# Start-up reordering: half-unit load and split of the first weight unit, two-part load of the end token rows, earlier constants, and a new first-strip matmul order

A Trainium2 kernel in raw Bass, reviewed for correctness before it was run.

## The reference

~~~python
import jax, jax.numpy as jnp
from jax import lax
import numpy as np
D_MODEL = 2048
BATCH = 1
SEQ = 256
DEPTH = 1
DEC_BATCH = 8
DEC_SEQ = 1
PAST_LEN = 2048
PAGE_SIZE = 128
N_META = 16
N_HEADS = 8
DK = D_MODEL // 16
DV = D_MODEL // N_HEADS
D_CONV = D_MODEL
CONV_W = 3
D_FF = 11 * D_MODEL // 4
CHUNK = 128
EPS = 1e-6
D_IN_PROJ = 4 * D_CONV + 2 * N_HEADS * DK + 3 * N_HEADS * DV + 2 * N_HEADS
kernel_name = 'hybrid_shortconv_mlstm_decoder_step'
def rmsnorm(x, g):
    xf = x.astype(jnp.float32)
    y = xf * lax.rsqrt(jnp.mean(xf * xf, axis=-1, keepdims=True) + EPS)
    return (y * g.astype(jnp.float32)).astype(x.dtype)
def causal_dwconv(u, buf, w):
    t = u.shape[1]
    full = jnp.concatenate([buf.astype(u.dtype), u], axis=1)
    y = full[:, 0:t] * w[0]
    for j in range(1, CONV_W):
        y = y + full[:, j:j + t] * w[j]
    return y, full[:, t:]
def mlstm_chunk(state, inp):
    c_prev, n_prev, m_prev = state
    q, k, v, ig, lf = inp
    l = q.shape[2]
    b = jnp.cumsum(lf, axis=-1)
    causal = jnp.tril(jnp.ones((l, l), dtype=bool))
    dmat = jnp.where(causal, b[..., :, None] - b[..., None, :] + ig[..., None, :], -jnp.inf)
    m_t = jnp.maximum(b + m_prev[..., None], jnp.max(dmat, axis=-1))
    w_ts = jnp.exp(dmat - m_t[..., None])
    s = jnp.einsum('bhtd,bhsd->bhts', q, k) * w_ts
    decay = jnp.exp(b + m_prev[..., None] - m_t)
    num = decay[..., None] * jnp.einsum('bhtd,bhdv->bhtv', q, c_prev) + jnp.einsum('bhts,bhsv->bhtv', s, v)
    den = decay * jnp.einsum('bhtd,bhd->bht', q, n_prev) + jnp.sum(s, axis=-1)
    h = num / jnp.maximum(jnp.abs(den), jnp.exp(-m_t))[..., None]
    m_last = m_t[..., -1]
    g = jnp.exp(b[..., -1:] - b + ig - m_last[..., None])
    carry = jnp.exp(b[..., -1] + m_prev - m_last)
    c_new = carry[..., None, None] * c_prev + jnp.einsum('bhs,bhsd,bhsv->bhdv', g, k, v)
    n_new = carry[..., None] * n_prev + jnp.einsum('bhs,bhsd->bhd', g, k)
    return (c_new, n_new, m_last), h
def mlstm_sequence(q, k, v, ig, lf, state, first):
    state, h_first = mlstm_chunk(state, (q[:, :, :first], k[:, :, :first], v[:, :, :first],
                                         ig[:, :, :first], lf[:, :, :first]))
    rest = q.shape[2] - first
    if rest == 0:
        return h_first, state
    nc = rest // CHUNK
    def to_chunks(a):
        a = a[:, :, first:]
        a = a.reshape(a.shape[0], a.shape[1], nc, CHUNK, *a.shape[3:])
        return jnp.moveaxis(a, 2, 0)
    state, h_rest = lax.scan(mlstm_chunk, state, tuple(to_chunks(a) for a in (q, k, v, ig, lf)))
    h_rest = jnp.moveaxis(h_rest, 0, 2)
    h_rest = h_rest.reshape(h_rest.shape[0], h_rest.shape[1], rest, DV)
    return jnp.concatenate([h_first, h_rest], axis=2), state
def block(x, c0, n0, m0, sc0, fc0, first, norm1_g, w_in, b_if, w_shortconv, w_out,
          norm2_g, w_up, w_ffconv, w_down):
    bsz, t, _ = x.shape
    h = rmsnorm(x, norm1_g)
    z = h @ w_in
    sizes = (D_CONV, D_CONV, D_CONV, N_HEADS * DK, N_HEADS * DK, N_HEADS * DV,
             N_HEADS * DV, 2 * N_HEADS, D_CONV, N_HEADS * DV)
    u, cg, bg, q, k, v, o, gif, g_a, g_b = jnp.split(z, np.cumsum(sizes)[:-1].tolist(), axis=-1)
    conv_out, sc = causal_dwconv(cg * u, sc0, w_shortconv)
    a_out = bg * conv_out
    def to_heads(a, d):
        return a.reshape(bsz, t, N_HEADS, d).transpose(0, 2, 1, 3).astype(jnp.float32)
    qh = to_heads(q, DK)
    kh = to_heads(k, DK) * (DK ** -0.5)
    vh = to_heads(v, DV)
    gif = (gif + b_if).astype(jnp.float32).transpose(0, 2, 1)
    ig = gif[:, :N_HEADS]
    lf = jax.nn.log_sigmoid(gif[:, N_HEADS:])
    state0 = (c0.astype(jnp.float32), n0.astype(jnp.float32), m0.astype(jnp.float32))
    hb, (c, n, m) = mlstm_sequence(qh, kh, vh, ig, lf, state0, first)
    hb = hb.transpose(0, 2, 1, 3).reshape(bsz, t, N_HEADS * DV).astype(x.dtype)
    b_out = jax.nn.sigmoid(o) * hb
    mix = jax.nn.sigmoid(g_a) * a_out + jax.nn.sigmoid(g_b) * b_out
    x = x + mix @ w_out
    h2 = rmsnorm(x, norm2_g)
    up, fc = causal_dwconv(h2 @ w_up, fc0, w_ffconv)
    x = x + (jax.nn.silu(up[..., D_FF:]) * up[..., :D_FF]) @ w_down
    return x, c, n, m, sc, fc
def setup_inputs(seed: int = 0) -> dict:
    key = jax.random.key(seed)
    ks = jax.random.split(key, 20)
    def nrm(k, shape, scale):
        return jax.random.normal(k, shape, jnp.float32) * scale
    return {
        'x_prompt': nrm(ks[0], (BATCH, SEQ, D_MODEL), 1.0),
        'x_sample': nrm(ks[1], (DEC_BATCH, DEC_SEQ, D_MODEL), 1.0),
        'state_mlstm_C': nrm(ks[2], (DEPTH, DEC_BATCH, N_HEADS, DK, DV), DK ** -0.5),
        'state_mlstm_n': nrm(ks[3], (DEPTH, DEC_BATCH, N_HEADS, DK), DK ** -0.5),
        'state_mlstm_m': nrm(ks[4], (DEPTH, DEC_BATCH, N_HEADS), 1.0),
        'state_shortconv': nrm(ks[5], (DEPTH, DEC_BATCH, CONV_W - 1, D_CONV), 0.5),
        'state_ffnconv': nrm(ks[6], (DEPTH, DEC_BATCH, CONV_W - 1, 2 * D_FF), 0.5),
        'meta_tokens': nrm(ks[7], (N_META, D_MODEL), 1.0),
        'norm1_g': 1.0 + nrm(ks[8], (DEPTH, D_MODEL), 0.02),
        'w_in': nrm(ks[9], (DEPTH, D_MODEL, D_IN_PROJ), D_MODEL ** -0.5),
        'b_if': jnp.concatenate([nrm(ks[10], (DEPTH, N_HEADS), 0.1),
                                 3.0 + nrm(ks[11], (DEPTH, N_HEADS), 0.5)], axis=-1),
        'w_shortconv': nrm(ks[12], (DEPTH, CONV_W, D_CONV), CONV_W ** -0.5),
        'w_out': nrm(ks[13], (DEPTH, D_MODEL, D_MODEL), D_MODEL ** -0.5),
        'norm2_g': 1.0 + nrm(ks[14], (DEPTH, D_MODEL), 0.02),
        'w_up': nrm(ks[15], (DEPTH, D_MODEL, 2 * D_FF), D_MODEL ** -0.5),
        'w_ffconv': nrm(ks[16], (DEPTH, CONV_W, 2 * D_FF), CONV_W ** -0.5),
        'w_down': nrm(ks[17], (DEPTH, D_FF, D_MODEL), D_FF ** -0.5),
        'norm_f_g': 1.0 + nrm(ks[18], (D_MODEL,), 0.02),
    }
def reference(x_prompt, x_sample, state_mlstm_C, state_mlstm_n, state_mlstm_m, state_shortconv,
              state_ffnconv, meta_tokens, norm1_g, w_in, b_if, w_shortconv, w_out, norm2_g,
              w_up, w_ffconv, w_down, norm_f_g):
    bsz = x_prompt.shape[0]
    meta = jnp.broadcast_to(meta_tokens.astype(x_prompt.dtype)[None], (bsz, N_META, D_MODEL))
    xp = jnp.concatenate([meta, x_prompt], axis=1)
    xs = x_sample
    pc, pn, pm, psc, pfc = [], [], [], [], []
    sc_l, sn_l, sm_l, ssc_l, sfc_l = [], [], [], [], []
    for l in range(DEPTH):
        xp, c, n, m, sc, fc = block(
            xp,
            jnp.zeros((bsz, N_HEADS, DK, DV), jnp.float32),
            jnp.zeros((bsz, N_HEADS, DK), jnp.float32),
            jnp.zeros((bsz, N_HEADS), jnp.float32),
            jnp.zeros((bsz, CONV_W - 1, D_CONV), xp.dtype),
            jnp.zeros((bsz, CONV_W - 1, 2 * D_FF), xp.dtype),
            N_META, norm1_g[l], w_in[l], b_if[l], w_shortconv[l], w_out[l],
            norm2_g[l], w_up[l], w_ffconv[l], w_down[l])
        pc.append(c); pn.append(n); pm.append(m); psc.append(sc); pfc.append(fc)
        xs, c, n, m, sc, fc = block(
            xs, state_mlstm_C[l], state_mlstm_n[l], state_mlstm_m[l], state_shortconv[l],
            state_ffnconv[l], xs.shape[1], norm1_g[l], w_in[l], b_if[l], w_shortconv[l],
            w_out[l], norm2_g[l], w_up[l], w_ffconv[l], w_down[l])
        sc_l.append(c); sn_l.append(n); sm_l.append(m); ssc_l.append(sc); sfc_l.append(fc)
    y_prompt = rmsnorm(xp, norm_f_g)[:, N_META:]
    y_sample = rmsnorm(xs, norm_f_g)
    return (y_prompt, y_sample,
            jnp.stack(pc), jnp.stack(pn), jnp.stack(pm), jnp.stack(psc), jnp.stack(pfc),
            jnp.stack(sc_l), jnp.stack(sn_l), jnp.stack(sm_l), jnp.stack(ssc_l), jnp.stack(sfc_l))
_drawn_inputs = setup_inputs
def setup_inputs(seed=0):
    import zlib
    import numpy as np
    out = dict(_drawn_inputs(seed))
    spreads = {}
    factors = {'norm2_g': 2.904, 'norm_f_g': 2.826}
    for name, (base, spread) in spreads.items():
        noise = np.random.default_rng([zlib.crc32(name.encode()), seed]).standard_normal(out[name].shape)
        drawn = base * np.exp(spread * noise) if base else spread * noise
        out[name] = __import__('jax').numpy.asarray(drawn.astype(out[name].dtype))
    for name, factor in factors.items():
        out[name] = (out[name] * factor).astype(out[name].dtype)
    return out
~~~

## The kernel before

This version passed the check below.

Parts that the change does not touch are left out, as marked.

~~~python
import numpy as np
import concourse.bass as bass
from concourse import mybir
from contextlib import ExitStack
def hybrid_decoder_step(nc, ins, outs, scratch_rows, scratch_v, scratch_q):
    f32, f32r = mybir.dt.float32, mybir.dt.float32r
    ALU, ACT = mybir.AluOpType, mybir.ActivationFunctionType
    (x_prompt, x_sample, state_C, state_n, state_m, state_sconv, state_fconv, meta, norm1_g,
     w_in, b_if, w_sconv, w_out, norm2_g, w_up, w_fconv, w_down, norm_f_g) = ins
    (y_prompt, y_sample, p_C, p_n, p_m, p_sconv, p_fconv,
     s_C, s_n, s_m, s_sconv, s_fconv) = outs
    P = 128
    D = w_in.shape[1]
    NMETA = meta.shape[0]
    SEQ = x_prompt.shape[1]
    NS = x_sample.shape[0]
    H = state_C.shape[2]
    DK, DV = state_C.shape[3], state_C.shape[4]
    DFF = w_down.shape[1]
    EPS = 1e-6
    KSCALE = DK ** -0.5
    KT = D // P
    FT = DFF // P
    TP = NMETA + SEQ
    NT = TP + NS
    CW = w_sconv.shape[1]
    C0 = NMETA - 2 * (CW - 1)
    M0 = NMETA - (CW - 1)
    NCU = NT - C0
    NM = NT - M0
    PM = TP - M0
    NF = NT - NMETA
    T2 = TP - 2 * P
    TL = NT - 2 * P
    NLAST = CW - 1 + NS
    OU, OC, OB = 0, D, 2 * D
    OQ = 3 * D
    OK = OQ + H * DK
    OV = OK + H * DK
    OO = OV + H * DV
    OIF = OO + H * DV
    OGA = OIF + 2 * H
    OGB = OGA + D
    GS = P // NS
    JG = DK // GS
    QC = DV + 8
    PB = 6 * KT + CW * 2 * FT + 8
    KU = 8
    RING = 4
    HST = 5
    PST = 6
    CH = 2
    FC = FT // CH
    DOWN_UNITS = ((0, 8), (8, 8), (16, FC - 16))
    HEAD_U = 32
    U_B = H * HEAD_U
    U_C = U_B + 2 * KT
    U_CH = 4 * FC + 3 * KT
    S_B = U_B // 2
    S_C = S_B + KT
    S_CH = 2 * FC + KT
    U_END = U_C + CH * U_CH
    R_EM, R_ES, R_DEC, R_W, RW = PM, 2 * PM, 2 * PM + NS, 2 * PM + 2 * NS, 2 * PM + 3 * NS
# ... lines 64 to 66 left out
    WG = W2 + T2
    WN = WG + 3
    Q2P, Q3P, Q4P = 32, 64, 96
    TK = Q3P + T2
    GF = 32
    Q = 32
    NQ = P // Q
    FR = NS * (CW - 1) * 2 * FT
    WR = CW * 2 * FT
    whole = WR // Q * Q
    FB = (2 * FT + Q - 1) // Q
    LAST = 16 * (4 * NQ + 2)
    GR = GF + H
    GL = 2 * GF
    GM = GL + GR
    ctx = ExitStack()
    with ctx:
        def sb(name, shape, dt=f32):
            return ctx.enter_context(nc.sbuf_tensor(name, shape, dt))
        def sem(name):
            return ctx.enter_context(nc.semaphore(name))
# ... lines 88 to 112 left out
        REGION = (nc.sbuf_usable_end - base - 64) // 32 * 32
# ... lines 114 to 249 left out
        yt = at("yt", [P, 2, D])
        cursor[0] = FC * NF * 4
        ys = at("ys", [P, P])
        xs = at("xs", [P, KT, NS])
        cursor[0] = cursor_co
        uo = at("uo", [P, NLAST, FB, Q])
        bank = [ctx.enter_context(nc.psum_tensor(f"strip{i}", [P, 512], f32)) for i in range(RING)]
        aux = [ctx.enter_context(nc.psum_tensor(f"aux{i}", [P, 512], f32)) for i in range(4)]
        unit_landed = [sem(f"unit_landed{i}") for i in range(RING)]
        hi_done = sem("hi_done")
        lo_done = sem("lo_done")
        unit_used = sem("unit_used")
        evacuated = sem("evacuated")
        norm_in, params_in, states_in, gates_in = sem("norm_in"), sem("params_in"), sem("states_in"), sem("gates_in")
        x_in = [sem(f"x_in{q}") for q in range(4)]
        ends_in = sem("ends_in")
        half_hi, first_lo, mp_done, bias_done = sem("half_hi"), sem("first_lo"), sem("mp_done"), sem("bias_done")
        fconv_in, f_ready = sem("fconv_in"), sem("f_ready")
        const_done = sem("const_done")
        norm_turned, params_turned, copied = sem("norm_turned"), sem("params_turned"), sem("copied")
        x_turned, x_copied, x_kept, xh_done, xl_done = (
            sem("x_turned"), sem("x_copied"), sem("x_kept"), sem("xh_done"), sem("xl_done"))
        gw_split, gz_done, scale_done, msq_clear, bias_in = (
            sem("gw_split"), sem("gz_done"), sem("scale_done"), sem("msq_clear"), sem("bias_in"))
        ssq_done, ms_done, rms_done, rtok_done, diag_done = (
            sem("ssq_done"), sem("ms_done"), sem("rms_done"), sem("rtok_done"), sem("diag_done"))
# ... lines 276 to 319 left out
        def _(sp):
# ... lines 321 to 324 left out
            def load_x(q):
                for j, a, b, src in x_t:
                    c = slice(q * D // 4, (q + 1) * D // 4)
                    sp.dma_start(x_tok[a:b, j, c], src[:, c]).then_inc(x_in[q], 16)
            def load(u, slot, src, kk):
                sp.wait_ge(lo_done, u + 1)
                sp.dma_start(w_raw[:, slot, 0:kk * P].rearrange("p (k n) -> p k n", k=kk),
                             src).then_inc(unit_landed[slot], 16)
            w_in_v = w_in[0].rearrange("(k p) n -> p k n", p=P)
            w_out_v = w_out[0].rearrange("(k p) n -> p k n", p=P)
# ... lines 335 to 341 left out
                    load_strip(n * HEAD_U + 2 * s, 2 * s, w_in_v, c)
            def first_front():
                def first_unit(s, h, c):
                    load(2 * s + h, 2 * s + h, w_in_v[:, h * KU:(h + 1) * KU, c:c + P], KU)
                def third_unit(slot, c, h, done, value):
                    sp.wait_ge(done, value)
                    sp.dma_start(w_raw[:, slot, :].rearrange("p (k n) -> p k n", k=KU),
                                 w_in_v[:, h * KU:(h + 1) * KU, c:c + P]).then_inc(unit_landed[slot], 16)
                load_x(0)
                first_unit(0, 0, OQ)
                load_x(1)
                first_unit(1, 0, OK)
                load_x(2)
                first_unit(0, 1, OQ)
                load_x(3)
                first_unit(1, 1, OK)
                sp.dma_start(gw[:, :, :], w_in[0].rearrange("(k p) n -> p k n", p=P)[:, :, OIF:OIF + 2 * H])\
                 .then_inc(gates_in, 16)
                third_unit(0, OV, 0, first_lo, 1)
# ... lines 361 to 363 left out
                sp.dma_start(var_rows[3 * KT:6 * KT, :], w_sconv[0].rearrange("c (j p) -> (c j) p", p=P))\
                 .then_inc(params_in, 16)
                sp.wait_ge(const_done, 6)
                sp.dma_start(sc_rows[:, :, :], state_sconv[0].rearrange("b t (j p) -> (b t j) p", p=P)
                            .rearrange("(h r) p -> r h p", h=2)).then_inc(states_in, 16)
                sp.dma_start(n_rows[:, :], state_n[0].rearrange("b h k -> (b h) k")).then_inc(states_in, 16)
                sp.dma_start(m_rows[:, :], state_m[0]).then_inc(states_in, 16)
                for c in range(2):
                    sp.dma_start(b_row[:, c * GF:c * GF + H], b_if[:, c * H:(c + 1) * H]).then_inc(bias_in, 16)
                third_unit(2, OV + P, 0, first_lo, 2)
                third_unit(1, OV, 1, lo_done, RING + 2)
# ... lines 375 to 398 left out
                            load(i * 12 + (u1 + 3 * q + h), (3 * q + h) % RING,
                                 w_down_v[:, c * FC + k:c * FC + k + kk, bass.ds(i * (4 * P) + q * P, P)], kk)
            for i, c in enumerate((slice(0, P), slice(P, D // 2), slice(D // 2, D))):
                sp.wait_ge(y_done, i + 1)
                sp.dma_start(y_prompt[0, 0:P, c], yt[:, 0, c]).then_inc(stored, 16)
            sp.wait_ge(y_done, 4)
            sp.dma_start(y_sample[:, 0, :].rearrange("b (m c) -> m b c", c=P), ys[:, :]).then_inc(stored, 16)
        @block.gpsimd
        def _(g):
            g.memset(ident[:, :], 0.0).then_inc(const_done, 1)
            g.memset(ones[:, :], 1.0).then_inc(const_done, 1)
            g.wait_ge(const_done, 2)
            g.affine_select(out=ident[:, :], in_=ident[:, :], compare_op=ALU.not_equal, fill=1.0,
                            base=0, pattern=[[-1, P]], channel_multiplier=1).then_inc(const_done, 1)
            g.memset(acc[:, :], 0.0).then_inc(const_done, 1)
            g.memset(msq[:, :], 1.0).then_inc(msq_clear, 1)
            g.memset(b_row[:, :], 0.0).then_inc(const_done, 1)
            g.memset(a3[:, :, :], 0.0).then_inc(const_done, 1)
            g.memset(ones_row[:, :], 1.0).then_inc(const_done, 1)
            g.memset(up_last[:, :, 2 * FT:], 0.0).then_inc(pads_clear, 1)
            g.memset(lasts[:, :, KT:], 0.0).then_inc(pads_clear, 1)
            g.memset(tails[:, :], 0.0).then_inc(pads_clear, 1)
            g.memset(gws[:, :, :].bitcast(f32), 0.0).then_inc(gw_split, 1)
            g.wait_ge(hi_done, 2)
            g.wait_ge(first_lo, 1)
            g.tensor_tensor(w_lo[:, 2, :], w_raw[:, 2, :], w_hi[:, 2, :].bitcast(f32), ALU.subtract)\
             .then_inc(first_lo, 1)
            for i, u in enumerate((1, 3)):
                g.wait_ge(hi_done, i + 3)
                g.tensor_tensor(w_lo[:, u, :], w_raw[:, u, :], w_hi[:, u, :].bitcast(f32), ALU.subtract)\
                 .then_inc(lo_done, 2)
            g.wait_ge(gates_in, 16)
            g.wait_ge(gw_split, 1)
# ... lines 432 to 436 left out
            for c in (0, 1):
                o = c * GF
                g.tensor_tensor(gws[:, :, GL + o:GL + o + H], gw[:, :, c * H:(c + 1) * H],
                                gws[:, :, o:o + H].bitcast(f32), ALU.subtract).then_inc(gw_split, 1)
            g.wait_ge(gz_done, 1)
            g.wait_ge(scale_done, 1)
            g.memset(mask[:, :], 1.0).then_inc(const_done, 1)
            g.memset(arg[:, :], 0.0).then_inc(const_done, 1)
            g.memset(pt[:, :], 0.0).then_inc(const_done, 1)
            g.memset(v_hi[:, 0:2, :].bitcast(f32), 1.0).then_inc(const_done, 1)
            g.memset(v_hi[:, 2, :].bitcast(f32), 0.0).then_inc(const_done, 1)
            g.memset(k_hi[:, :, :].bitcast(f32), 0.0).then_inc(const_done, 1)
            g.memset(v_lo[:, :, DV:].bitcast(f32), 0.0).then_inc(const_done, 1)
            g.memset(p_tail[:, :].bitcast(f32), 0.0).then_inc(const_done, 1)
            g.wait_ge(const_done, 15)
            for p0 in (Q2P, Q3P):
                g.memset(v_hi[p0:p0 + T2, 2, DV:].bitcast(f32), 1.0).then_inc(const_done, 1)
            g.wait_ge(const_done, 17)
            for c0, q0, s0, nr, nq in ((0, M0, 0, P, PM), (W1, P, P, P, PM - Q1), (W2, 2 * P, 2 * P, T2, T2)):
                g.affine_select(out=mask[0:nr, c0:c0 + nq], in_=mask[0:nr, c0:c0 + nq], compare_op=ALU.is_ge,
                                fill=0.0, base=q0 - s0, pattern=[[1, nq]], channel_multiplier=-1)\
                 .then_inc(const_done, 1)
            scv = scn[:, 0:2 * P].rearrange("p (b t j) -> p t j b", b=NS, t=CW - 1)
            g.wait_ge(copied, 3)
            def spread(lo, n):
                return vecs[:, lo:lo + n].unsqueeze(2).broadcast_to([P, n, NS])
            ts = tmp_s[:, :, :]
# ... lines 464 to 477 left out
            def back(n, first=False):
# ... lines 479 to 486 left out
                g.tensor_tensor(wsc[:, :], rb[:, R_W:R_W + NS], scale_t[:, :], ALU.mult).then_inc(wsc_done, 1)
                g.tensor_tensor(qkd[:, :, 2], dec, ones[:, 0:NS], ALU.mult).then_inc(qkd_done, 1)
                g.wait_ge(evacuated, out_of(s0 + 1))
                g.tensor_tensor(qkd[:, :, 0], q_t[:, PM:NM], ones[:, 0:NS], ALU.mult).then_inc(qkd_done, 1)
                g.wait_ge(wsc_done, n + 1)
                g.tensor_tensor(qkd[:, :, 1], tails[:, T2:T2 + NS], wsc[:, :], ALU.mult).then_inc(qkd_done, 1)
                g.tensor_tensor(sn[:, :], scn[:, 2 * P:].rearrange("p (b h) -> p b h", b=NS)[:, :, bass.ds(n, 1)]
                                .rearrange("p b a -> p (b a)"), dec, ALU.mult).then_inc(sn_done, 1)
# ... lines 495 to 503 left out
                for jj in range(2):
# ... lines 505 to 510 left out
                    if jj == 0:
                        ps = n * PST
                        g.wait_ge(p_done, n + 1)
                        g.tensor_tensor(wx[:, Q1:PM], pt[:, Q1:PM], pt[:, W1:W2], ALU.add).then_inc(psum_step, 1)
                        g.tensor_tensor(wx[:, 0:Q1], pt[:, 0:Q1], ones[:, 0:Q1], ALU.mult).then_inc(psum_step, 1)
                        g.tensor_tensor(wx[:, PM:NM], q_t[:, PM:NM], sn[:, :], ALU.mult).then_inc(psum_step, 1)
                        g.wait_ge(psum_step, ps + 1)
# ... lines 518 to 568 left out
            for m in range(KT):
                g.wait_ge(sq_done, m + 2)
                g.wait_ge(acc_done, m + 1)
                g.tensor_tensor(acc[:, :], acc[:, :], sqs[:, :], ALU.add).then_inc(acc_done, 1)
                if m == 0:
                    g.wait_ge(mix_split, 2 * KT)
# ... lines 575 to 589 left out
            g.wait_ge(r2_spread, 1)
            g.memset(acc[:, :], 0.0).then_inc(acc_clear, 1)
            g.memset(rfm[:, :], 1.0).then_inc(acc_clear, 1)
            g.tensor_tensor(each[:, :].rearrange("p (m b) -> p m b", b=NS), ident[0:NS, 0:NS].unsqueeze(1).broadcast_to([NS, KT, NS]),
                            ones[0:NS, :].rearrange("p (m b) -> p m b", b=NS), ALU.mult).then_inc(each_done, 1)
            with g.Fori(0, FT) as f:
                g.wait_ge(sig_f, f + 1)
# ... lines 597 to 609 left out
            for m in range(KT, 2 * KT - 1):
                g.wait_ge(sq_done, m + 2)
                g.wait_ge(acc_done, m + 1)
                g.tensor_tensor(acc[:, 0:NF], acc[:, 0:NF], sqs[:, 0:NF], ALU.add).then_inc(acc_done, 1)
                if m == KT:
                    g.wait_ge(up_turned, 1)
# ... lines 616 to 618 left out
        def _(act):
            def split_hi(u, slot, n16):
                act.wait_ge(unit_landed[slot], n16)
                act.wait_ge(unit_used, u + 1)
                act.activation(w_hi[:, slot, :], w_raw[:, slot, :], ACT.Copy).then_inc(hi_done, 1)
            def step(n, per, base_u, i):
                u4 = n * per + (base_u + i + RING)
                split_hi(u4, i % RING, n * (16 * per // RING) + 16 * ((base_u + i) // RING + 2))
            act.dma_start(var_rows[0:KT, :], norm1_g[0].rearrange("(j p) -> j p", p=P)).then_inc(norm_in, 16)
            act.dma_start(x_tok[0:NMETA, 0, :], meta).then_inc(ends_in, 16)
            act.dma_start(x_tok[T2:TL, 2, :], x_sample[:, 0, :]).then_inc(ends_in, 16)
            act.wait_ge(norm_turned, 1)
            act.activation(vecs[:, 0:KT], aux[0][:, 0:KT], ACT.Copy).then_inc(copied, 1)
            act.wait_ge(copied, 1)
            for k in range(KT):
                act.wait_ge(x_turned, k + 1)
                act.activation(xh[:, k, :], x_bank[k % 6][:, 0:NT], ACT.Copy, scale=vecs[:, k:k + 1])\
                 .then_inc(xh_done, 1)
                if k == 3:
                    act.wait_ge(unit_landed[0], 16)
                    act.activation(w_hi[:, 0, 0:KU * P // 2], w_raw[:, 0, 0:KU * P // 2], ACT.Copy).then_inc(half_hi, 1)
                    act.activation(w_hi[:, 0, KU * P // 2:], w_raw[:, 0, KU * P // 2:], ACT.Copy).then_inc(hi_done, 1)
                for kept in (k - 2, k) if k % 4 == 3 else ():
                    act.wait_ge(xl_done, kept + 1)
                    act.activation(xres[:, kept, :], x_bank[kept % 6][:, 0:NT], ACT.Copy).then_inc(x_copied, 1)
                if k == 7:
                    act.wait_ge(hi_done, 2)
                    split_hi(1, 1, 16)
            act.wait_ge(hi_done, 4)
            def squares(j):
                r = P if j < 2 else TL
                if j > 0:
                    act.wait_ge(ssq_done, j)
                act.activation(sq_junk[0:r, :], x_tok[0:r, j, :], ACT.Square, accum_out=ssq[0:r, j:j + 1])\
                 .then_inc(ssq_done, 1)
            act.wait_ge(const_done, 5)
            act.activation(scale_t[:, :], ones[:, 0:NS], ACT.Copy, scale=KSCALE).then_inc(scale_done, 1)
            act.wait_ge(ends_in, 16 * 2)
            for q in range(4):
                act.wait_ge(x_in[q], 16 * 3)
            for j in range(3):
                squares(j)
            state_C_v = state_C[0].rearrange("b h (g j) v -> h g b (j v)", j=JG)
            s_C_v = s_C[0].rearrange("b h (g j) v -> h g b (j v)", j=JG)
            def front(n, first=False):
                for i in range(8):
                    step(n, HEAD_U, 0, i)
# ... lines 666 to 668 left out
                    if first and i == 2:
                        act.wait_ge(params_turned, 1)
                        act.activation(vecs[:, KT:6 * KT], aux[0][:, KT:6 * KT], ACT.Copy).then_inc(copied, 1)
                        act.activation(b_col[:, :], aux[0][0:GR, PB:PB + 1], ACT.Copy).then_inc(bias_done, 1)
                        act.activation(mp[:, :], aux[0][0:H, PB + 8:PB + 8 + NS], ACT.Copy).then_inc(mp_done, 1)
                        act.wait_ge(f_turned, 1)
                        act.activation(scn[:, :], aux[2][:, 0:2 * P + NS * H], ACT.Copy).then_inc(copied, 1)
                    if first and i == 4:
                        act.wait_ge(g_step, 5)
# ... lines 678 to 704 left out
            def sample_values():
                act.activation(v24[:, 0:P], aux[3][Q2P:Q2P + T2 + NS, 0:P], ACT.Copy)
                act.activation(v24[:, P:DV], aux[3][Q3P:Q3P + T2 + NS, 0:P], ACT.Copy).then_inc(vs_done, 1)
            def token_values():
                act.activation(v_hi[:, 0:2, 0:DV], aux[1][:, :].rearrange("p (j v) -> p j v", j=2), ACT.Copy)
                act.activation(v_1[:, :], aux[1][:, DV:2 * DV], ACT.Copy).then_inc(v_kept, 1)
            def last_values():
                for w, q0 in enumerate((Q2P, Q3P)):
                    for p0 in (Q2P, Q3P):
                        act.activation(v_hi[p0:p0 + T2, 2, w * P:(w + 1) * P], aux[3][q0:q0 + T2, 0:P], ACT.Copy)
            def back(n, first=False, last=False):
                j0 = n * 2
                s0 = n * 16
                for i in range(8, HEAD_U):
# ... lines 719 to 725 left out
                    if i == 9:
                        act.wait_ge(arg_done, n + 1)
                        act.activation(wx[:, :], arg[:, :], ACT.Exp).then_inc(exp_done, 1)
                        if not first:
                            act.wait_ge(kv_turned, n + 1)
                            sample_values()
                            act.activation(qkd24[:, :], aux[3][Q4P:Q4P + 3 * NS, 0:P], ACT.Copy).then_inc(vs_done, 1)
                            store_v(n)
                            store_q(n)
# ... lines 735 to 743 left out
                    if i == 11 and first:
                        act.wait_ge(qkd_turned, n + 1)
                        act.activation(qkd24[:, :], aux[1][0:3 * NS, QC:QC + P], ACT.Copy).then_inc(vs_done, 1)
                        store_q(n)
                    if i == 11:
                        act.wait_ge(p_done, n + 1)
                        act.activation(p_main[:, :], pt[:, 0:W1], ACT.Copy).then_inc(p_kept, 1)
                    if i == (12 if first else 11):
                        act.wait_ge(vs_stored, n * 32 + 32)
# ... lines 753 to 838 left out
            act.wait_ge(y_copied, 2 * (KT // 4 - 1))
            act.activation(yt[:, 1, 0:D // 2], yt[:, 1, 0:D // 2], ACT.Copy, scale=rf[:, 1:2]).then_inc(y1_done, 1)
            act.wait_ge(y1_done, 1)
            act.dma_start(y_prompt[0, P:2 * P, 0:D // 2], yt[:, 1, 0:D // 2]).then_inc(stored, 16)
            act.activation(yt[:, 1, D // 2:D * 3 // 4], yt[:, 1, D // 2:D * 3 // 4], ACT.Copy, scale=rf[:, 1:2])
            act.wait_ge(y_turned, KT)
            act.activation(yt[:, 1, D * 3 // 4:D], aux[1][:, :], ACT.Copy, scale=rf[:, 1:2]).then_inc(y1_done, 1)
            act.wait_ge(y1_done, 2)
            act.dma_start(y_prompt[0, P:2 * P, D // 2:D], yt[:, 1, D // 2:D]).then_inc(stored, 16)
# ... lines 848 to 854 left out
        def _(v):
            def split_lo(u, slot):
                v.wait_ge(hi_done, u + 1)
                v.tensor_tensor(w_lo[:, slot, :], w_raw[:, slot, :], w_hi[:, slot, :].bitcast(f32),
                                ALU.subtract).then_inc(lo_done, 1)
            def step(n, per, base_u, i):
                split_lo(n * per + (base_u + i + RING), i % RING)
            def take(u, b, out, c0, width):
                v.wait_ge(unit_used, used(u))
                v.tensor_tensor(out, bank[b][:, 0:width], rbc[:, c0:c0 + width], ALU.mult).then_inc(evacuated, 1)
            def take_kv(u, b, out, tail):
                v.wait_ge(unit_used, used(u))
                v.tensor_tensor(out, bank[b][:, 0:2 * P], rbc[:, 0:2 * P], ALU.mult)
                v.tensor_tensor(tails[:, tail:tail + NT - 2 * P], bank[b][:, 2 * P:NT], rbc[:, 2 * P:NT], ALU.mult)\
# ... lines 869 to 880 left out
            v.wait_ge(pads_clear, 3)
            v.wait_ge(const_done, 3)
            v.tensor_reduce(sel[:, :], ident[:, :].rearrange("p (g b) -> p b g", b=NS), mybir.AxisListType.X, ALU.add)\
             .then_inc(sel_done, 1)
            for k in range(KT):
                v.wait_ge(xh_done, k + 1)
                v.scalar_tensor_tensor(out=xl[:, k, :], in0=x_bank[k % 6][:, 0:NT], scalar=vecs[:, k:k + 1],
                                       in1=xh[:, k, :].bitcast(f32), op0=ALU.mult, op1=ALU.subtract)\
                                        .then_inc(xl_done, 1)
                if k % 2 == 1:
                    v.tensor_copy(xres[:, k - 1, :], x_bank[(k - 1) % 6][:, 0:NT]).then_inc(x_kept, 1)
                if k == 3:
                    v.wait_ge(half_hi, 1)
                    v.wait_ge(hi_done, 1)
                    v.tensor_tensor(w_lo[:, 0, :], w_raw[:, 0, :], w_hi[:, 0, :].bitcast(f32), ALU.subtract)\
                     .then_inc(first_lo, 1)
                if k in (3, 11):
                    u = 2 if k == 3 else 3
                    v.wait_ge(unit_landed[u], 16)
                    if k == 11:
                        v.wait_ge(hi_done, 3)
                    v.tensor_scalar(w_hi[:, u, :], w_raw[:, u, :], 1.0, None, ALU.mult).then_inc(hi_done, 1)
            v.wait_ge(lo_done, RING + 4)
            v.wait_ge(ssq_done, 3)
            v.wait_ge(msq_clear, 1)
            v.tensor_scalar(msq[:, 0:2], ssq[:, 0:2], 1.0 / D, EPS, ALU.mult, ALU.add).then_inc(ms_done, 1)
            v.tensor_scalar(msq[0:TL, 2:3], ssq[0:TL, 2:3], 1.0 / D, EPS, ALU.mult, ALU.add).then_inc(ms_done, 1)
            def norm_rows():
                v.wait_ge(rms_done, 1)
# ... lines 910 to 915 left out
            def front(n, first=False):
                u0 = n * HEAD_U
                s0 = n * 16
                for i in range(8):
# ... lines 920 to 922 left out
                    if first and i == 3:
# ... lines 924 to 931 left out
                        v.tensor_tensor(gz[:, :], gz[:, :], rbc[0:GR, :], ALU.mult).then_inc(g_step, 1)
                        v.wait_ge(bias_done, 1)
                        v.wait_ge(g_step, 3)
                        v.tensor_scalar(gz[:, :], gz[:, :], b_col[:, :], None, ALU.add).then_inc(g_step, 1)
# ... lines 936 to 939 left out
                    if first and i == 4:
# ... lines 941 to 943 left out
                        v.scalar_tensor_tensor(out=lf[:, :], in0=gz[GF:GR, :], scalar=0.0, in1=gabs[GF:GR, :],
                                               op0=ALU.min, op1=ALU.subtract).then_inc(s_step, 1)
                        v.wait_ge(s_step, 1)
                        v.tensor_tensor_scan(bcum[:, :], ones_row[:, :], lf[:, 0:TP], 0.0, ALU.mult, ALU.add)\
                         .then_inc(s_step, 1)
                        v.wait_ge(s_step, 2)
                        v.tensor_tensor(a_row[:, :], ig[:, 0:TP], bcum[:, :], ALU.subtract).then_inc(s_step, 1)
                        v.wait_ge(s_step, 3)
                        v.tensor_tensor_scan(a_max[:, :], ones_row[:, :], a_row[:, :], 0.0, ALU.mult, ALU.max)\
                         .then_inc(s_step, 1)
                        v.wait_ge(mp_done, 1)
                        v.tensor_tensor(lf_m[:, :], lf[:, TP:NT], mp[:, :], ALU.add).then_inc(s_step, 1)
                        v.wait_ge(s_step, 5)
# ... lines 957 to 974 left out
                    if first and i == 7:
                        v.wait_ge(a_turned, 1)
                        v.tensor_copy(a3[:, 0:2, :], aux[1][:, 0:2 * H].rearrange("p (j h) -> p j h", j=2))\
                         .then_inc(a3_done, 1)
                        v.tensor_copy(a3[0:T2, 2, :], aux[1][0:T2, 2 * H:3 * H]).then_inc(a3_done, 1)
                        v.wait_ge(a3_done, 2)
                    if i == 7:
# ... lines 982 to 1147 left out
            for c in range(CH):
                u0 = U_C + c * U_CH
                s0 = S_C + c * S_CH
                with v.Fori(0, FC // 2) as n:
                    for p in range(2):
# ... lines 1153 to 1182 left out
                        v.tensor_tensor(tile_of(hl, fl, 0, NF), hid[:, :], tile_of(hh, fl, 0, NF).bitcast(f32),
                                        ALU.subtract).then_inc(hid_split, 1)
                u1 = u0 + 4 * FC
                s1 = s0 + 2 * FC
                if c == 0:
                    with v.Fori(0, KT // 4) as n:
                        for q in range(4):
                            step(n, 12, u1, 3 * q)
                            step(n, 12, u1, 3 * q + 1)
                            v.wait_ge(unit_used, used(n * 12 + (u1 + 3 * q + 2)))
                            m = n * 4 + q
                            v.tensor_tensor(tile_of(xres, m, NMETA, NT), bank[q][:, 0:NF], tile_of(xres, m, NMETA, NT),
# ... lines 1195 to 1201 left out
            for m in range(KT):
                for i in range(3):
                    if u1 + 3 * m + i + RING < U_END:
                        step(0, 12, u1, 3 * m + i)
                v.wait_ge(unit_used, used(u1 + 3 * m + 2))
                if m >= 2:
                    v.wait_ge(sq_done, KT + m)
# ... lines 1209 to 1231 left out
            v.wait_ge(s_turned, 2)
            v.tensor_copy(rs[:, :], aux[3][:, 1:2]).then_inc(rf_step, 1)
            v.wait_ge(rf_step, 8)
            v.tensor_scalar(ys[:, :], aux[2][:, 0:P], rs[:, :], None, ALU.mult).then_inc(y_done, 1)
        @block.tensor
        def _(pe):
            def turn(out, in_, k):
                return pe.transpose(out, in_, ident[0:k, 0:k])
            pe.sem_inc(unit_used, RING)
            pe.wait_ge(const_done, 3)
            pe.wait_ge(const_done, 4)
            def warm(count):
                for _ in range(count):
                    pe.matmul(aux[1][:, 0:NM], ones[:, :], acc[:, :], start=True, stop=True)
            warm(5)
            pe.wait_ge(norm_in, 16)
            turn(aux[0][:, 0:KT], var_rows[0:KT, :], KT).then_inc(norm_turned, 1)
            warm(3)
            def turn_x(lo, hi):
                pe.wait_ge(x_in[lo // 4], 16 * 3)
                if lo > 0:
                    free = hi - len(x_bank)
                    pe.wait_ge(xl_done, free)
                    pe.wait_ge(x_kept, (free + 1) // 2)
                    pe.wait_ge(x_copied, free // 2)
                def part(k, j):
                    n = P if j < 2 else TL
                    return turn(x_bank[k % 6][:, j * P:j * P + n], x_tok[0:n, j, k * P:(k + 1) * P], n)
                if lo == 0:
                    for k in range(lo, hi):
                        part(k, 1)
                    pe.wait_ge(ends_in, 16 * 2)
                    for k in range(lo, hi):
                        part(k, 0)
                    for k in range(lo, hi):
                        part(k, 2).then_inc(x_turned, 1)
                else:
                    for k in range(lo, hi):
                        part(k, 2)
                    for k in range(lo, hi):
                        part(k, 0)
                        part(k, 1).then_inc(x_turned, 1)
            def first_hi(s, lo, hi):
                c0 = M0 if s == 0 else 0
                for k in range(lo, hi):
                    if s == 0 and k == 0:
                        pe.wait_ge(half_hi, 1)
                    elif k % KU == 0 or (s == 0 and k == 4):
                        pe.wait_ge(hi_done, 1 + s + 2 * (k // KU))
                    pe.wait_ge(xl_done, k + 1)
                    w = slice(k % KU * P, (k % KU + 1) * P)
                    for t, xt in enumerate((xh, xl)):
                        mm = pe.matmul(bank[s][:, 0:NT - c0], w_hi[:, 2 * s + k // KU, w], xt[:, k, c0:NT],
                                       start=(k == 0 and t == 0), stop=False)
                return mm
            def first_lo_part(s, lo, hi, last=False):
                c0 = M0 if s == 0 else 0
                h = lo // KU
                if h == 0:
                    pe.wait_ge(first_lo, s + 1)
                else:
                    pe.wait_ge(lo_done, RING + 2 * (s + 1))
                for k in range(lo, hi):
                    pe.wait_ge(xh_done, k + 1)
                    mm = pe.matmul(bank[s][:, 0:NT - c0], w_lo[:, 2 * s + h, (k - h * KU) * P:(k - h * KU + 1) * P],
                                   xh[:, k, c0:NT], start=False, stop=(last and k == KT - 1))
                return mm
            def gates(lo, hi):
                for k in range(lo, hi):
                    for t, xt in enumerate((xh, xl)):
                        mm = pe.matmul(aux[1][0:GM, 0:NT], gws[:, k, :], xt[:, k, :], start=(k == 0 and t == 0),
                                       stop=(k == KT - 1 and t == 1))
                return mm
            turn_x(0, 4)
            warm(6)
            first_hi(0, 0, 4)
            turn_x(4, 8)
            first_lo_part(0, 0, 4)
            first_hi(1, 0, 4)
            first_hi(0, 4, 6)
            first_lo_part(0, 4, 8)
            first_hi(0, 6, 8).then_inc(unit_used, 1)
            first_lo_part(1, 0, 4)
            turn_x(8, 12)
            first_hi(1, 4, 8)
            first_lo_part(1, 4, 8)
            turn_x(12, 16)
            first_hi(0, 8, 12)
            first_lo_part(0, 8, 12)
            first_hi(1, 8, 12)
            first_hi(0, 12, 16)
            first_lo_part(0, 12, 16, True).then_inc(unit_used, 2)
            first_hi(1, 12, 16)
            first_lo_part(1, 8, 16, True).then_inc(unit_used, 1)
            pe.wait_ge(x_kept, KT // 2)
            pe.wait_ge(x_copied, KT // 2)
            pe.wait_ge(gw_split, 5)
            gates(0, KT).then_inc(gz_done, 1)
            pe.wait_ge(params_in, 16 * 3)
# ... lines 1331 to 1337 left out
            turn(aux[2][:, 2 * P:2 * P + NS * H], n_rows[:, :], NS * H).then_inc(f_turned, 1)
            def unit(u, slot, b, k0, kk, rh, rl, c0, c1, first, last, waits=(), frees=1):
                pe.wait_ge(hi_done, u + 1)
                for k in range(kk):
                    for at_k, sm, value in waits:
# ... lines 1343 to 1353 left out
                if frees:
                    mm.then_inc(unit_used, frees)
            def strip(s, u, i, b, rh, rl, c0, c1, need=(), between=None):
                for h in range(2):
                    if h == 1 and between is not None:
                        between()
                    waits = [(k - h * KU, sm, x) for k, sm, x in need if k // KU == h]
                    if h == 1:
                        waits.append((2, evacuated, s + 2))
                    unit(u + h, (i + h) % RING, b, h * KU, KU, rh, rl, c0, c1, h == 0, h == 1, waits)
            def tiles_ready(done, per, start, n):
                return [(0, done, start + per * (n // 2)), (n // 2, done, start + per * (n - 2)),
# ... lines 1366 to 1513 left out
_INS = ['x_prompt', 'x_sample', 'state_mlstm_C', 'state_mlstm_n', 'state_mlstm_m', 'state_shortconv',
# ... lines 1515 to 1523 left out
def kernel(**inputs):
# ... lines 1525 to 1530 left out
    ins = [nc.dram_tensor(f"in_{n}", arrays[n].shape, f32, kind="ExternalInput").ap() for n in _INS]
    outs = [nc.dram_tensor(f"out_{i}", s, f32, kind="ExternalOutput").ap() for i, s in enumerate(out_shapes(arrays))]
    nb, heads, _, dv = arrays['state_mlstm_C'].shape[1:]
    seq_w = arrays['x_prompt'].shape[1] + arrays['w_shortconv'].shape[1] - 1
    rows = nc.dram_tensor("scratch_rows", (heads, 2 * seq_w + 3 * nb), f32, kind="Internal").ap()
    vrows = nc.dram_tensor("scratch_v", (heads, nb * dv), f32, kind="Internal").ap()
    qrows = nc.dram_tensor("scratch_q", (heads, nb * 3 * arrays['state_mlstm_C'].shape[3]), f32, kind="Internal").ap()
# ... lines 1538 to 1541 left out
~~~

## The change

The change shortens the time before the first useful matmul. The first weight unit arrives and is split in two halves. ScalarE and VectorE take the first half as soon as two x tiles are turned, and GpSimd takes the low part of the second half. Meta and sample rows load their first quarter of columns ahead of the rest, `ones` and `acc` are cleared before `ident`, and TensorE interleaves transposes with hi/lo products in place of some warm-up matmuls.

~~~diff
--- before.py
+++ after.py
@@ -255,16 +255,18 @@
         uo = at("uo", [P, NLAST, FB, Q])
         bank = [ctx.enter_context(nc.psum_tensor(f"strip{i}", [P, 512], f32)) for i in range(RING)]
         aux = [ctx.enter_context(nc.psum_tensor(f"aux{i}", [P, 512], f32)) for i in range(4)]
         unit_landed = [sem(f"unit_landed{i}") for i in range(RING)]
+        half_landed = sem("half_landed")
         hi_done = sem("hi_done")
         lo_done = sem("lo_done")
         unit_used = sem("unit_used")
         evacuated = sem("evacuated")
         norm_in, params_in, states_in, gates_in = sem("norm_in"), sem("params_in"), sem("states_in"), sem("gates_in")
         x_in = [sem(f"x_in{q}") for q in range(4)]
-        ends_in = sem("ends_in")
-        half_hi, first_lo, mp_done, bias_done = sem("half_hi"), sem("first_lo"), sem("mp_done"), sem("bias_done")
+        ends_first, ends_in = sem("ends_first"), sem("ends_in")
+        half_hi, half_lo, first_lo, mp_done, bias_done = (
+            sem("half_hi"), sem("half_lo"), sem("first_lo"), sem("mp_done"), sem("bias_done"))
         fconv_in, f_ready = sem("fconv_in"), sem("f_ready")
         const_done = sem("const_done")
         norm_turned, params_turned, copied = sem("norm_turned"), sem("params_turned"), sem("copied")
         x_turned, x_copied, x_kept, xh_done, xl_done = (
@@ -347,9 +349,15 @@
                     sp.wait_ge(done, value)
                     sp.dma_start(w_raw[:, slot, :].rearrange("p (k n) -> p k n", k=KU),
                                  w_in_v[:, h * KU:(h + 1) * KU, c:c + P]).then_inc(unit_landed[slot], 16)
                 load_x(0)
-                first_unit(0, 0, OQ)
+                for k in (0, KU // 2):
+                    sp.dma_start(w_raw[:, 0, k * P:(k + KU // 2) * P].rearrange("p (k n) -> p k n", k=KU // 2),
+                                 w_in_v[:, k:k + KU // 2, OQ:OQ + P])\
+                     .then_inc(half_landed if k == 0 else unit_landed[0], 16)
+                    if k == 0:
+                        sp.dma_start(x_tok[0:NMETA, 0, D // 4:D], meta[:, D // 4:D]).then_inc(ends_in, 16)
+                        sp.dma_start(x_tok[T2:TL, 2, D // 4:D], x_sample[:, 0, D // 4:D]).then_inc(ends_in, 16)
                 load_x(1)
                 first_unit(1, 0, OK)
                 load_x(2)
                 first_unit(0, 1, OQ)
@@ -404,22 +412,27 @@
             sp.wait_ge(y_done, 4)
             sp.dma_start(y_sample[:, 0, :].rearrange("b (m c) -> m b c", c=P), ys[:, :]).then_inc(stored, 16)
         @block.gpsimd
         def _(g):
+            g.memset(ones[:, :], 1.0).then_inc(const_done, 1)
+            g.memset(acc[:, :], 0.0).then_inc(const_done, 1)
             g.memset(ident[:, :], 0.0).then_inc(const_done, 1)
-            g.memset(ones[:, :], 1.0).then_inc(const_done, 1)
-            g.wait_ge(const_done, 2)
+            g.wait_ge(const_done, 3)
             g.affine_select(out=ident[:, :], in_=ident[:, :], compare_op=ALU.not_equal, fill=1.0,
                             base=0, pattern=[[-1, P]], channel_multiplier=1).then_inc(const_done, 1)
-            g.memset(acc[:, :], 0.0).then_inc(const_done, 1)
             g.memset(msq[:, :], 1.0).then_inc(msq_clear, 1)
             g.memset(b_row[:, :], 0.0).then_inc(const_done, 1)
             g.memset(a3[:, :, :], 0.0).then_inc(const_done, 1)
             g.memset(ones_row[:, :], 1.0).then_inc(const_done, 1)
             g.memset(up_last[:, :, 2 * FT:], 0.0).then_inc(pads_clear, 1)
             g.memset(lasts[:, :, KT:], 0.0).then_inc(pads_clear, 1)
             g.memset(tails[:, :], 0.0).then_inc(pads_clear, 1)
             g.memset(gws[:, :, :].bitcast(f32), 0.0).then_inc(gw_split, 1)
+            g.wait_ge(half_lo, 1)
+            g.wait_ge(hi_done, 1)
+            b = slice(KU * P // 2, KU * P)
+            g.tensor_tensor(w_lo[:, 0, b], w_raw[:, 0, b], w_hi[:, 0, b].bitcast(f32), ALU.subtract)\
+             .then_inc(first_lo, 1)
             g.wait_ge(hi_done, 2)
             g.wait_ge(first_lo, 1)
             g.tensor_tensor(w_lo[:, 2, :], w_raw[:, 2, :], w_hi[:, 2, :].bitcast(f32), ALU.subtract)\
              .then_inc(first_lo, 1)
@@ -624,20 +637,22 @@
             def step(n, per, base_u, i):
                 u4 = n * per + (base_u + i + RING)
                 split_hi(u4, i % RING, n * (16 * per // RING) + 16 * ((base_u + i) // RING + 2))
             act.dma_start(var_rows[0:KT, :], norm1_g[0].rearrange("(j p) -> j p", p=P)).then_inc(norm_in, 16)
-            act.dma_start(x_tok[0:NMETA, 0, :], meta).then_inc(ends_in, 16)
-            act.dma_start(x_tok[T2:TL, 2, :], x_sample[:, 0, :]).then_inc(ends_in, 16)
+            act.dma_start(x_tok[0:NMETA, 0, 0:D // 4], meta[:, 0:D // 4]).then_inc(ends_first, 16)
+            act.dma_start(x_tok[T2:TL, 2, 0:D // 4], x_sample[:, 0, 0:D // 4]).then_inc(ends_first, 16)
             act.wait_ge(norm_turned, 1)
             act.activation(vecs[:, 0:KT], aux[0][:, 0:KT], ACT.Copy).then_inc(copied, 1)
             act.wait_ge(copied, 1)
             for k in range(KT):
                 act.wait_ge(x_turned, k + 1)
                 act.activation(xh[:, k, :], x_bank[k % 6][:, 0:NT], ACT.Copy, scale=vecs[:, k:k + 1])\
                  .then_inc(xh_done, 1)
+                if k == 1:
+                    act.wait_ge(half_landed, 16)
+                    act.activation(w_hi[:, 0, 0:KU * P // 2], w_raw[:, 0, 0:KU * P // 2], ACT.Copy).then_inc(half_hi, 1)
                 if k == 3:
                     act.wait_ge(unit_landed[0], 16)
-                    act.activation(w_hi[:, 0, 0:KU * P // 2], w_raw[:, 0, 0:KU * P // 2], ACT.Copy).then_inc(half_hi, 1)
                     act.activation(w_hi[:, 0, KU * P // 2:], w_raw[:, 0, KU * P // 2:], ACT.Copy).then_inc(hi_done, 1)
                 for kept in (k - 2, k) if k % 4 == 3 else ():
                     act.wait_ge(xl_done, kept + 1)
                     act.activation(xres[:, kept, :], x_bank[kept % 6][:, 0:NT], ACT.Copy).then_inc(x_copied, 1)
@@ -652,8 +667,9 @@
                 act.activation(sq_junk[0:r, :], x_tok[0:r, j, :], ACT.Square, accum_out=ssq[0:r, j:j + 1])\
                  .then_inc(ssq_done, 1)
             act.wait_ge(const_done, 5)
             act.activation(scale_t[:, :], ones[:, 0:NS], ACT.Copy, scale=KSCALE).then_inc(scale_done, 1)
+            act.wait_ge(ends_first, 16 * 2)
             act.wait_ge(ends_in, 16 * 2)
             for q in range(4):
                 act.wait_ge(x_in[q], 16 * 3)
             for j in range(3):
@@ -886,15 +902,15 @@
                 v.wait_ge(xh_done, k + 1)
                 v.scalar_tensor_tensor(out=xl[:, k, :], in0=x_bank[k % 6][:, 0:NT], scalar=vecs[:, k:k + 1],
                                        in1=xh[:, k, :].bitcast(f32), op0=ALU.mult, op1=ALU.subtract)\
                                         .then_inc(xl_done, 1)
-                if k % 2 == 1:
-                    v.tensor_copy(xres[:, k - 1, :], x_bank[(k - 1) % 6][:, 0:NT]).then_inc(x_kept, 1)
-                if k == 3:
+                if k == 1:
+                    a = slice(0, KU * P // 2)
                     v.wait_ge(half_hi, 1)
-                    v.wait_ge(hi_done, 1)
-                    v.tensor_tensor(w_lo[:, 0, :], w_raw[:, 0, :], w_hi[:, 0, :].bitcast(f32), ALU.subtract)\
-                     .then_inc(first_lo, 1)
+                    v.tensor_tensor(w_lo[:, 0, a], w_raw[:, 0, a], w_hi[:, 0, a].bitcast(f32), ALU.subtract)\
+                     .then_inc(half_lo, 1)
+                for kept in (0, 2) if k == 3 else (k - 1,) if k > 3 and k % 2 == 1 else ():
+                    v.tensor_copy(xres[:, kept, :], x_bank[kept % 6][:, 0:NT]).then_inc(x_kept, 1)
                 if k in (3, 11):
                     u = 2 if k == 3 else 3
                     v.wait_ge(unit_landed[u], 16)
                     if k == 11:
@@ -1237,17 +1253,17 @@
         def _(pe):
             def turn(out, in_, k):
                 return pe.transpose(out, in_, ident[0:k, 0:k])
             pe.sem_inc(unit_used, RING)
-            pe.wait_ge(const_done, 3)
-            pe.wait_ge(const_done, 4)
+            pe.wait_ge(const_done, 2)
             def warm(count):
                 for _ in range(count):
                     pe.matmul(aux[1][:, 0:NM], ones[:, :], acc[:, :], start=True, stop=True)
             warm(5)
+            pe.wait_ge(const_done, 4)
             pe.wait_ge(norm_in, 16)
             turn(aux[0][:, 0:KT], var_rows[0:KT, :], KT).then_inc(norm_turned, 1)
-            warm(3)
+            warm(1)
             def turn_x(lo, hi):
                 pe.wait_ge(x_in[lo // 4], 16 * 3)
                 if lo > 0:
                     free = hi - len(x_bank)
@@ -1257,16 +1273,19 @@
                 def part(k, j):
                     n = P if j < 2 else TL
                     return turn(x_bank[k % 6][:, j * P:j * P + n], x_tok[0:n, j, k * P:(k + 1) * P], n)
                 if lo == 0:
-                    for k in range(lo, hi):
-                        part(k, 1)
+                    for k0 in range(lo, hi, 2):
+                        for k in (k0, k0 + 1):
+                            part(k, 1)
+                        if k0 == lo:
+                            pe.wait_ge(ends_first, 16 * 2)
+                        for k in (k0, k0 + 1):
+                            part(k, 0)
+                        for k in (k0, k0 + 1):
+                            part(k, 2).then_inc(x_turned, 1)
+                else:
                     pe.wait_ge(ends_in, 16 * 2)
-                    for k in range(lo, hi):
-                        part(k, 0)
-                    for k in range(lo, hi):
-                        part(k, 2).then_inc(x_turned, 1)
-                else:
                     for k in range(lo, hi):
                         part(k, 2)
                     for k in range(lo, hi):
                         part(k, 0)
@@ -1275,8 +1294,10 @@
                 c0 = M0 if s == 0 else 0
                 for k in range(lo, hi):
                     if s == 0 and k == 0:
                         pe.wait_ge(half_hi, 1)
+                    elif s == 0 and k in (1, 2, 3):
+                        pass
                     elif k % KU == 0 or (s == 0 and k == 4):
                         pe.wait_ge(hi_done, 1 + s + 2 * (k // KU))
                     pe.wait_ge(xl_done, k + 1)
                     w = slice(k % KU * P, (k % KU + 1) * P)
@@ -1286,9 +1307,11 @@
                 return mm
             def first_lo_part(s, lo, hi, last=False):
                 c0 = M0 if s == 0 else 0
                 h = lo // KU
-                if h == 0:
+                if s == 0 and hi <= KU // 2:
+                    pe.wait_ge(half_lo, 1)
+                elif h == 0:
                     pe.wait_ge(first_lo, s + 1)
                 else:
                     pe.wait_ge(lo_done, RING + 2 * (s + 1))
                 for k in range(lo, hi):
@@ -1302,23 +1325,24 @@
                         mm = pe.matmul(aux[1][0:GM, 0:NT], gws[:, k, :], xt[:, k, :], start=(k == 0 and t == 0),
                                        stop=(k == KT - 1 and t == 1))
                 return mm
             turn_x(0, 4)
-            warm(6)
-            first_hi(0, 0, 4)
+            warm(1)
+            first_hi(0, 0, 2)
+            first_lo_part(0, 0, 2)
+            first_hi(0, 2, 4)
+            first_lo_part(0, 2, 4)
             turn_x(4, 8)
-            first_lo_part(0, 0, 4)
             first_hi(1, 0, 4)
-            first_hi(0, 4, 6)
-            first_lo_part(0, 4, 8)
-            first_hi(0, 6, 8).then_inc(unit_used, 1)
+            first_hi(0, 4, 8)
+            first_lo_part(0, 4, 8).then_inc(unit_used, 1)
             first_lo_part(1, 0, 4)
+            first_hi(1, 4, 8)
             turn_x(8, 12)
-            first_hi(1, 4, 8)
             first_lo_part(1, 4, 8)
-            turn_x(12, 16)
             first_hi(0, 8, 12)
             first_lo_part(0, 8, 12)
+            turn_x(12, 16)
             first_hi(1, 8, 12)
             first_hi(0, 12, 16)
             first_lo_part(0, 12, 16, True).then_inc(unit_used, 2)
             first_hi(1, 12, 16)
~~~

## The check

The check is the build for the chip, then a run in the instruction-level simulator with its race detector on. The run must end, and the outputs must be finite and agree with the reference within bounds. The ways it can end:

A. it passes
B. a data race: two accesses to the same memory (SBUF, PSUM or DRAM) that nothing orders, a PSUM bank conflict among them
C. a semaphore race: a wait that different increments can meet, or an increment or clear that is not ordered with a wait and can change what the wait sees
D. deadlock or hang: instructions wait on each other for ever, whether the build finds the cycle, the simulator stops, or the run times out
E. NaN or inf turns up in an output or on the way
F. wrong values: finite, but they differ from the reference by more than the check allows
G. a read of memory that was never written or still holds another tile's data, or an access out of bounds
H. the build refuses the kernel: no space, an operand or instruction that the hardware rules do not allow, or a check of the builder such as low-precision accumulation
I. the chip stops the program with an error

## The review, before the run

With D=2048: KT=16, KU=8, NT=280, RING=4, D//4=512.

**hi_done (least trusted).** It has two writers during start-up.
- ScalarE at k==3 writes the second half of `w_hi[:, 0]` and increments.
- VectorE at k==3 writes `w_hi[:, 2, :]` and increments.
- ScalarE's slot 1 follows `act.wait_ge(hi_done, 2)`, and VectorE's slot 3 follows `v.wait_ge(hi_done, 3)`. The counter was therefore built as a strict sequence.

The first link of that sequence was `v.wait_ge(hi_done, 1)` in VectorE's old k==3 block. That block moved to k==1, waits only on `half_hi`, and the hi_done wait is gone.

Nothing replaces it. Before VectorE's slot 2 increment come only these:
- `xh_done` 4, which ScalarE raises before it waits for `unit_landed[0]` and writes the second half.
- Two PSUM copies with no wait.
- `unit_landed[2]`, a DMA that SP issues without waiting for ScalarE.

The two increments are therefore unordered. The new GpSimd code does `g.wait_ge(hi_done, 1)` and then reads `w_hi[:, 0, b]`, and VectorE's slot 2 increment can satisfy that wait while ScalarE is still writing that half. `half_lo` covers only the first half.

In likely timing ScalarE arrives first, because slot 2 lands later, so the values would probably be right. A detector that asks which increments can meet a wait should object. TensorE is safe: `first_hi(1, 0, 4)` waits for hi_done 2, which needs both increments, before `first_hi(0, 4, 8)` waits for 1.

**const_done.** The order is now ones 1, acc 2, ident memset 3, affine_select 4. TensorE waits 2 before `warm` and 4 before `turn`, which is right. VectorE still has `v.wait_ge(const_done, 3)` before reading `ident` for `sel`, and 3 no longer covers the select. The preceding `v.wait_ge(pads_clear, 3)` is met by GpSimd's later `tails` memset, so in-order completion covers it. That is weak style but ordered. Counts 5, 6, 7, 15 and 17 keep their meaning.

**first_lo and w_raw slot 0.** GpSimd makes both increments now. First_lo 1 follows `half_lo` and the second-half subtraction. Apart from the hi_done fault, SP's overwrite of slot 0 in `third_unit(0, OV, 0, first_lo, 1)` comes after both halves are read. `unit_landed[0]` still gets 16, then 32; `half_landed` gets 16 once. TensorE uses `half_lo` for tiles 0–3 and `first_lo` 1 for 4–7.

**PSUM x banks.** `x_kept` now counts tiles 0 and 2 at k==3, then 4, 6 and so on, eight in all.
- `turn_x(4, 8)` needs xl_done 2, x_kept 1, x_copied 1: tiles 0 and 1.
- `turn_x(8, 12)` needs 6/3/3: tiles up to 5.
- `turn_x(12, 16)` needs 10/5/5: tiles up to 9.

Each count covers every reader of the reused banks. VectorE's later copies are of even tiles and ScalarE's of odd tiles, so they use different banks.

**End rows.** `ends_first` covers columns 0–511, which is tiles 0–3. `ends_in` covers the rest and is waited for before tiles 4 and up. `squares` waits for both. Each receives 32.

**unit_used.** The first release moved to `first_lo_part(0, 4, 8)`, the last reader of slot 0. The later release of 2 follows the last uses of slots 1 and 2. Totals are unchanged.

**Deadlock.** After `turn_x(0, 4)`, ScalarE and VectorE can reach k=3 without further TensorE work. That gives half_hi, half_lo, xl_done 4 and x_kept 2, then the tiles for 4–8. At k==7 ScalarE makes its copies before waiting for hi_done 2. Later groups follow similarly; no cycle was found.

**Shapes and numerics.** The half views are 4×128 columns on both sides. Accumulation starts at k==0 with xh and stops at the last low product. Only the summation order changes.

Chances: A 0.12, B 0.14, C 0.65, D 0.03, E 0.01, F 0.02, G 0.02, H 0.01, I 0.00.

Forecast: C.

## The result

The version failed with a semaphore race.

~~~text
SemaphoreRace: Pool (I-978) waits for semaphore $105 hi_done >= 1, which can be met by Activation (I-1457) (incremented it to 1) and also by DVE (I-2652) (incremented it to 2): on hardware the wait may pass after either.
~~~

## The repair

A later version passed the same check. Against the failing version:

~~~diff
--- before.py
+++ after.py
@@ -907,20 +907,19 @@
                     a = slice(0, KU * P // 2)
                     v.wait_ge(half_hi, 1)
                     v.tensor_tensor(w_lo[:, 0, a], w_raw[:, 0, a], w_hi[:, 0, a].bitcast(f32), ALU.subtract)\
                      .then_inc(half_lo, 1)
                 for kept in (0, 2) if k == 3 else (k - 1,) if k > 3 and k % 2 == 1 else ():
                     v.tensor_copy(xres[:, kept, :], x_bank[kept % 6][:, 0:NT]).then_inc(x_kept, 1)
                 if k in (3, 11):
                     u = 2 if k == 3 else 3
                     v.wait_ge(unit_landed[u], 16)
-                    if k == 11:
-                        v.wait_ge(hi_done, 3)
+                    v.wait_ge(hi_done, 1 if k == 3 else 3)
                     v.tensor_scalar(w_hi[:, u, :], w_raw[:, u, :], 1.0, None, ALU.mult).then_inc(hi_done, 1)
             v.wait_ge(lo_done, RING + 4)
             v.wait_ge(ssq_done, 3)
             v.wait_ge(msq_clear, 1)
             v.tensor_scalar(msq[:, 0:2], ssq[:, 0:2], 1.0 / D, EPS, ALU.mult, ALU.add).then_inc(ms_done, 1)
             v.tensor_scalar(msq[0:TL, 2:3], ssq[0:TL, 2:3], 1.0 / D, EPS, ALU.mult, ALU.add).then_inc(ms_done, 1)
             def norm_rows():
                 v.wait_ge(rms_done, 1)
                 refine(P, slice(0, 3), rms, msq, rtok, rtok_done, 0)
~~~

## Why

**The lines.** During start-up `hi_done` has two writers. ScalarE increments it after `act.activation(w_hi[:, 0, KU * P // 2:], ...)` in its `k == 3` block. VectorE increments it after `v.tensor_scalar(w_hi[:, u, :], ...)` with u = 2, in its `k in (3, 11)` block at k = 3.

Before the change, VectorE ran `v.wait_ge(hi_done, 1)` in its `k == 3` block to make `w_lo[:, 0, :]`, ahead of its slot 2 increment. That wait guarded the subtraction. It also made ScalarE's increment always the first and VectorE's always the second.

The change split the subtraction. The first half went to VectorE at `k == 1` behind `half_hi`, and the second half went to GpSimd. The `hi_done` wait left VectorE with the old block.

**What orders the two increments now.** Nothing does. VectorE reaches slot 2 after `xh_done` 4, `half_hi` and `unit_landed[2]`. ScalarE raises `xh_done` 4 and `half_hi` before it waits for `unit_landed[0]`. `unit_landed[2]` comes from a different load.

GpSimd's new `g.wait_ge(hi_done, 1)` can therefore pass on either increment. In the simulated run ScalarE took the counter to 1 and VectorE took it to 2, and the tool names exactly those two for a Pool wait of `hi_done >= 1`. If VectorE's increment came first, GpSimd could read `w_hi[:, 0, b]` before ScalarE had finished writing it. `half_lo` covers only the other half.

**The repair.** The wait becomes `v.wait_ge(hi_done, 1 if k == 3 else 3)`. The `k == 3` value restores the lost link, so VectorE cannot increment until ScalarE has. Value 1 then means that the second half of slot 0 is written. The value 3 for `k == 11` is the old wait unchanged.

This is a cure: it adds the missing order and leaves GpSimd's wait as it was. It closes no cycle, because ScalarE's increment comes ahead of its `xl_done` waits in the `k == 3` block. The repair changes nothing else, and the repaired version passed.

**Not settled.** The message shows the order of one simulated run. How often the opposite order would occur, and what values it would give, was not run.

## On a chip

Harm is possible: if unit 2 lands and VectorE finishes before ScalarE has written the second half of `w_hi[:, 0]`, GpSimd can compute `w_lo` from stale data, and its `first_lo` increment then lets SP overwrite `w_raw` slot 0 while ScalarE may still be reading it. This rests on the code and on the Trainium skill's page "Trainium Architecture — The Big Picture", which says that engines run in parallel and synchronize only through semaphores. The likely timing puts ScalarE first, so the harm may be rare; it was not run on a chip.

## The review in hindsight

The review was right in letter and in cause. The deciding step was to treat `hi_done` as a strict sequence with two writers and to ask what had enforced its first link. It found that `v.wait_ge(hi_done, 1)` had moved away with the old `k == 3` block, then listed what still preceded VectorE's slot 2 increment and showed that none of it implied ScalarE's second-half write.

It also kept TensorE apart correctly: its wait for 1 comes after a wait for 2, which needs both increments, so only GpSimd's wait was exposed.

One small flaw is that the list introduced by "Before VectorE's slot 2 increment come only these" leaves out `v.wait_ge(half_hi, 1)` at `k == 1`. ScalarE raises that semaphore before the second half, so the conclusion stands.

## What to carry to other kernels

When work moves from one engine to another, look at every wait that moves or disappears with it. Such a wait may also have ordered a later increment by the same engine. For a counter with several writers and a wait for less than its total, list the increments that the wait counts and name the line that forces each of the others to follow them or the wait. Where a read relies on a wait for value n alone, check that every way of reaching n includes the write that will be read.
